# A change to a kernel

A Trainium2 kernel in Tile. Each change is traced through the code before it is run; then its result is given, and at the end why.

## The inputs

From the reference program:

~~~python
D_MODEL = 1024
BATCH = 1
SEQ = 512
DEPTH = 2
GRID_W = 64
CTX_LEN = 256
SSD_HEAD_DIM = 64
SSD_INNER = D_MODEL
SSD_HEADS = SSD_INNER // SSD_HEAD_DIM
SSD_GROUPS = 4
SSD_STATE = 128
SSD_GN = SSD_GROUPS * SSD_STATE
SSD_CONV_W = 5
SSD_CONV_DIM = SSD_INNER + 2 * SSD_GN
SSD_CHUNK = 128
NA_HEAD_DIM = 64
NA_WIDTH = D_MODEL // 2
NA_HEADS = NA_WIDTH // NA_HEAD_DIM
NA_WIN_ROWS = 8
NA_WIN_COLS = 16
DIFF_SUB_DIM = 64
DIFF_HEADS = D_MODEL // (2 * DIFF_SUB_DIM)
Q_BLOCK = 128
ROPE_BASE = 10000.0
D_FF = ((8 * D_MODEL // 3 + 255) // 256) * 256
FFN_CONV_W = 3
ALPHA = (2.0 * DEPTH) ** 0.25
BETA = (8.0 * DEPTH) ** -0.25
LN_EPS = 1e-5
RMS_EPS = 1e-5
N_EVEN = (DEPTH + 1) // 2
N_ODD = DEPTH // 2
HYB_SPLITS = [SSD_INNER, SSD_INNER + SSD_CONV_DIM, SSD_INNER + SSD_CONV_DIM + 2 * SSD_HEADS, SSD_INNER + SSD_CONV_DIM + 2 * SSD_HEADS + NA_WIDTH, SSD_INNER + SSD_CONV_DIM + 2 * SSD_HEADS + 2 * NA_WIDTH]
HYB_OUT = SSD_INNER + NA_WIDTH
~~~

The reference program's inputs, by name, type and shape:

~~~text
x: float32 [1, 512, 1024]
c: float32 [1, 1024]
ctx: float32 [1, 256, 1024]
c_ctx: float32 [1024]
ada_w: float32 [2, 1024, 6144]
ada_b: float32 [2, 6144]
ln1_g: float32 [2, 1024]
ln1_b: float32 [2, 1024]
ln2_g: float32 [2, 1024]
ln2_b: float32 [2, 1024]
ffn_w_up: float32 [2, 1024, 5632]
ffn_conv_w: float32 [2, 3, 5632]
ffn_conv_b: float32 [2, 5632]
ffn_w_down: float32 [2, 2816, 1024]
hyb_w_in: float32 [1, 1024, 4640]
ssd_conv_w: float32 [1, 5, 2048]
ssd_conv_b: float32 [1, 2048]
ssd_a_log: float32 [1, 2, 16]
ssd_dt_bias: float32 [1, 2, 16]
ssd_d: float32 [1, 2, 16]
ssd_norm_w: float32 [1, 1024]
na_rpb: float32 [1, 8, 15, 31]
hyb_w_out: float32 [1, 1536, 1024]
diff_w_in: float32 [1, 1024, 3072]
diff_lambda: float32 [1, 4, 64]
diff_subln_w: float32 [1, 128]
diff_w_out: float32 [1, 1024, 1024]
~~~

## The kernel

This version passes the check below. Parts that the changes do not touch are left out, as marked.

~~~python
import math
from contextlib import ExitStack
from itertools import chain
import numpy as np
import concourse.bass as bass
import concourse.tile as tile
from concourse import mybir
F32 = mybir.dt.float32
F32R = mybir.dt.float32r
I32 = mybir.dt.int32
AF = mybir.ActivationFunctionType
OP = mybir.AluOpType
AX = mybir.AxisListType.X
PSUM = bass.MemoryType.PSUM
DRAM = bass.MemoryType.DRAM
RIGHT = "right"
D = 1024
NX = 512
NCX = 256
NT = NX + NCX
KC = 8
GW = 64
D_FF = 2816
NF = D_FF // 128
H = 16
NEG = -1.0e30
ALPHA = (2.0 * 2) ** 0.25
LN_EPS = 1e-5
RMS_EPS = 1e-5
LAM_INIT = 0.8 - 0.6 * math.exp(-0.3 * 1)
CB_CHUNKS = [(0, 64), (64, 128), (192, 128), (320, 128), (448, 64)]
NA_BLOCKS = [((0, 1), 0, 192), ((1, 2), 64, 256), ((2, 3), 192, 256), ((3, 4), 320, 192)]
LOWER = 0
FR = 0.5
FO0 = 0.0
PREP0 = 3
AFFLOW = 0
GATEH = 2
LOP = 0
XY = 0
ORD = "C"
ZORD = (0, 1, 2)
ENG = ("AAAAAAAA", "DDDD", "PDPD")
class Ring:
    def __init__(self, *seq):
        self.seq, self.n = list(seq), 0
    def tile(self, shape, dtype, name, tag):
        pool, tag = self.seq[self.n % len(self.seq)]
        self.n += 1
        return pool.tile(shape, dtype, name=name, tag=tag)
def emit(tc, T, dbg=None):
# ... lines 52 to 55 left out
    def bcast(name, off, n, parts=128):
        t = T[name]
        return bass.AP(tensor=t.tensor, offset=t.offset + off, ap=[[0, parts], [1, n]])
    def dump(name, src):
        if name in dbg:
            nc.sync.dma_start(dbg[name], src)
    cst = enter(tc.tile_pool(name="cst", bufs=1))
    blk = enter(tc.tile_pool(name="blk", bufs=18))
    rawp = enter(tc.tile_pool(name="rawp", bufs=2))
    arp = enter(tc.tile_pool(name="arp", bufs=2))
    wf = enter(tc.tile_pool(name="wf", bufs=8))
    drp = enter(tc.tile_pool(name="drp", bufs=1, space=DRAM))
    pm2 = enter(tc.tile_pool(name="pm2", bufs=2, space=PSUM))
    MM = [(pm2, "mm")] * 2
    pmm = Ring(*MM)
    def load_c(name, shape, eng=None):
        t = cst.tile(shape, F32, name="c_" + name)
        (eng or nc.gpsimd).dma_start(t, T[name])
        return t
    cond0 = load_c("cond", [128, KC, 2], nc.sync)
    cond = cst.tile([128, KC, 32], F32, name="condp")
# ... lines 77 to 79 left out
    adab = load_c("ada_b", [128, 2, 6, KC], nc.scalar)
    Arow = cst.tile([128, 32], F32, name="Arow")
    nc.scalar.dma_start(Arow, bcast("a_log", 0, 32))
    dtb = cst.tile([128, 32], F32, name="dtb")
    nc.scalar.dma_start(dtb, bcast("dt_bias", 0, 32))
    dsk = cst.tile([128, 2, 16], F32, name="dsk")
    nc.scalar.dma_start(dsk.rearrange("p a b -> p (a b)"), bcast("ssd_d", 0, 32))
    ident, trif, trib, ones = (cons[:, i] for i in range(4))
    modT, biased = {}, set()
    scrM = drp.tile([2, 6, 2, 4, 2, 128], F32, name="scrM")
    W = (wf, "w")
    wring = [W]
    wcount = [0]
    def wchunk(src, shape, gate=None, eng=None):
        n = int(np.prod(shape))
        wp, tag = wring[wcount[0] % len(wring)]
        wcount[0] += 1
        hi = wp.tile([128, 1024], F32R, name="whi", tag=tag)
        lo = wp.tile([128, 1024], F32R, name="wlo", tag=tag)
        raw = rawp.tile([128, 1024], F32, name="raw", tag="raw")
# ... lines 100 to 104 left out
        return [t[:, :n].rearrange("p (a b) -> p a b", a=shape[0]) for t in (hi, lo)]
    def wrows(src, n, shape, eng=None):
        m = shape[0] * shape[1]
        return [wchunk(src[:, m * i:m * i + m], shape, None, eng) for i in range(n)]
    def ada_steps(l, w, h, pool, tag):
        ps = pool.tile([128, 512], F32, name="adaps", tag=tag)
        src = T["ada_w"][l].rearrange("(k p) c -> p k c", p=128)
        for k2 in range(0, KC, 2):
            raw = arp.tile([128, 2, 512], F32, name="araw", tag="ar")
            nc.sync.dma_start(raw, src[:, k2:k2 + 2, 1024 * w + 512 * h:1024 * w + 512 * h + 512])
            for i in range(2):
                for j in range(4):
                    nc.tensor.matmul(ps[32 * j:32 * j + 32, 0:128], cond[:, k2 + i, :], raw[:, i, 128 * j:128 * j + 128],
                                     start=(k2 + i == 0), stop=(k2 + i == KC - 1))
            if k2 < KC - 2:
                yield
        AB = raw[:, 0, 0:128]
        nc.scalar.copy(AB, ps[:, 0:128])
        if (l, w) not in modT:
            modT[l, w] = cst.tile([128, 2, KC], F32, name=f"mod{l}{w}")
        m = modT[l, w][:, :, 4 * h:4 * h + 4]
        for j in range(4):
            nc.sync.dma_start(scrM[l, w, h, j], AB[32 * j:32 * j + 2])
        for s in range(2):
            nc.sync.dma_start(m[:, s], scrM[l, w, h, :, s].rearrange("j p -> p j"))
        yield
    def ada(l, w, h):
        for _ in ada_steps(l, w, h, pmm, "mm"):
            pass
    def ada_first(w, q, pool):
        ps = pna.tile([128, 512], F32, name="adaps", tag="na")
        src = T["ada_w"][0].rearrange("(k p) c -> p k c", p=128)
        for k4 in range(0, KC, 4):
            raw = pool.tile([128, 4, 256], F32, name="araw", tag="st")
            nc.sync.dma_start(raw, src[:, k4:k4 + 4, 1024 * w + 256 * q:1024 * w + 256 * q + 256])
            for i in range(4):
                for j in range(4):
                    nc.tensor.matmul(ps[32 * j:32 * j + 32, 0:64], cond[:, k4 + i, :], raw[:, i, 64 * j:64 * j + 64],
                                     start=(k4 + i == 0), stop=(k4 + i == KC - 1))
        AB = raw[:, 0, 0:64]
        nc.scalar.copy(AB, ps[:, 0:64])
        if (0, w) not in modT:
            modT[0, w] = cst.tile([128, 2, KC], F32, name=f"mod0{w}")
        m = modT[0, w][:, :, 2 * q:2 * q + 2]
        nc.tensor.transpose(ps[0:64, 128:256], AB, ident)
        for r in range(2):
            nc.vector.tensor_copy(m[64 * r:64 * r + 64], ps[0:64, 128 + 32 * r:256].rearrange("p (j x) -> p x j", x=32)[:, 0:2, 0::2])
    def modv(l, w):
        t = modT[l, w]
        if (l, w) not in biased:
            biased.add((l, w))
            nc.vector.tensor_tensor(t, t, adab[:, l, w].unsqueeze(1).to_broadcast([128, 2, KC]), op=OP.add)
        return t
    def mod_params(l, which):
        sh, sc = modv(l, 3 * which), modv(l, 3 * which + 1)
        nc.vector.tensor_scalar(sc, sc, 1.0, None, op0=OP.add)
        return sc, sh
    def fold_ln(l, which, sc, sh):
        g, b = lnp[:, l, which, 0, :], lnp[:, l, which, 1, :]
        for s in range(2):
            t = cst.tile([128, KC], F32, name=f"fl{l}{which}{s}")
            nc.vector.tensor_tensor(t, sc[:, s], b, op=OP.mult)
            nc.vector.tensor_tensor(sh[:, s], sh[:, s], t, op=OP.add)
            nc.vector.tensor_tensor(sc[:, s], sc[:, s], g, op=OP.mult)
    def gate_rows(l, which, s, pool, tag, bufs=None):
        w = 3 * which + 2
        t = arp.tile([128, D], F32, name="grow", tag="ar")
        sm = scrM[l, w, :, :, s].rearrange("h j p -> (h j) p")
        nc.sync.dma_start(t.rearrange("p (a b) -> p a b", b=128), sm.unsqueeze(0).to_broadcast([128, 8, 128]))
        G = pool.tile([128, D], F32, name="G", tag=tag, bufs=bufs)
        nc.sync.dma_start(G, bcast("ada_br", (l * 6 + w) * D, D))
        nc.vector.tensor_tensor(G, G, t, op=OP.add)
        nc.scalar.activation(G, G, AF.Copy, scale=1.0 / ALPHA)
        return G
    def rsqrt_(x, pool):
        y = pool.tile([128, x.shape[1]], F32, name="rsy", bufs=4)
        nc.scalar.activation(y, x, AF.Sqrt)
        nc.vector.reciprocal(y, y)
        return y
    def alloc_u():
        ux = [blk.tile([128, 2, 512], F32R, name="ux", tag="b") for _ in range(KC)]
        uc = [blk.tile([128, 2, 2, 256], F32R, name="uc", tag="b") for _ in range(KC // 2)]
        return ux, uc
    def u_pair(u, kp, hl, tt):
        if tt < 4:
            return u[0][2 * kp + hl][:, :, 128 * tt:128 * tt + 128]
        return u[1][kp][:, hl, :, 128 * (tt - 4):128 * (tt - 4) + 128]
    def u_dst(u, kc, hl, tt):
        return u_pair(u, kc // 2, hl, tt)[:, kc % 2]
    def u_x(u, kc, hl):
        return u[0][kc // 2 * 2 + hl][:, kc % 2]
    def u_c(u, kc, hl):
        return u[1][kc // 2][:, hl, kc % 2]
    PASS = ((0, 0), (0, 1), (1, 0))
    def ct_mm(ps, w, rhs):
        n = len(PASS) * KC
        i = 0
        for kc in range(KC):
            for wi, ui in PASS:
                nc.tensor.matmul(ps, w[wi][:, kc], rhs(kc, ui), start=(i == 0), stop=(i == n - 1))
                i += 1
    def ct_x(ps, w, u, parts=1):
        m = NX // parts
        for o in range(0, NX, m):
            ct_mm(ps[:, o:o + m], w, lambda kc, ui: u_x(u, kc, ui)[:, o:o + m])
    def ct_c(ps, w, u):
        ct_mm(ps, w, lambda kc, ui: u_c(u, kc, ui))
    def tc_mm(ps, w, u, tt):
        n = len(PASS) * KC
        i = 0
        for kc in range(KC):
            for wi, ui in PASS:
                nc.tensor.matmul(ps, u_dst(u, kc, ui, tt), w[kc // 4][wi][:, kc % 4], start=(i == 0), stop=(i == n - 1))
                i += 1
    def evac(y, ps, G, hf, tmp, bs, eng):
        t = tmp.tile([128, 512], F32, name="ev", bufs=2)
        nc.vector.tensor_tensor(t, ps, G[:, 512 * hf:512 * hf + 512], op=OP.mult)
        yh = y[:, 512 * hf:512 * hf + 512]
        eng.tensor_tensor(yh, yh, t, op=OP.add)
        if bs is not None:
            nc.vector.bn_stats(bs[:, hf], yh)
    def add_ps(y, ps, hf, bs):
        yh = y[:, 512 * hf:512 * hf + 512]
        nc.vector.tensor_tensor(yh, yh, ps, op=OP.add)
        if bs is not None:
            nc.vector.bn_stats(bs[:, hf], yh)
    def new_stats(tmp):
        return tmp.tile([128, 2, 6], F32, name="bs", bufs=4)
    def mu_rs(bs, tmp):
        mv = tmp.tile([128, 2], F32, name="mv", bufs=4)
        nc.vector.bn_aggr(mv, bs.rearrange("p a b -> p (a b)"))
        ve = tmp.tile([128, 1], F32, name="ve", bufs=4)
        nc.vector.tensor_scalar(ve, mv[:, 1:2], LN_EPS / (ALPHA * ALPHA), None, op0=OP.add)
        return mv[:, 0:1], rsqrt_(ve, tmp)
    def ln_to_u(y, bs, tt, u, sc, sh, tmp, psp, tag, utag="uf", ubufs=2):
        mu, rs = mu_rs(bs, tmp)
        nb = tmp.tile([128, 1], F32, name="nb", bufs=4)
        nc.vector.scalar_tensor_tensor(nb, mu, -1.0, rs, op0=OP.mult, op1=OP.mult)
        s = 0 if tt < 4 else 1
        for kg in range(2):
            ys = y[:, 512 * kg:512 * kg + 512]
            nc.vector.tensor_scalar(ys, ys, mu, rs, op0=OP.subtract, op1=OP.mult)
            tp = psp.tile([128, 4, 128], F32, name="lntp", tag=tag)
# ... lines 248 to 250 left out
            uf = tmp.tile([128, 4, 128], F32, name="uf", tag=utag, bufs=ubufs)
# ... lines 252 to 266 left out
    def affine(y, gb):
        for c in range(0, D, 256):
            for t, op in zip(gb, (OP.mult, OP.add)):
                nc.gpsimd.tensor_tensor(y[:, c:c + 256], y[:, c:c + 256], t[:, c:c + 256], op=op)
    def gb_rows(l, which, pool, tag=None, bufs=None):
        out = []
        for i, nm in enumerate(("ln_g", "ln_b")):
            t = pool.tile([128, D], F32, name=f"gb{i}", tag=tag or f"gb{i}", bufs=bufs)
            nc.gpsimd.dma_start(t, bcast(nm, (l * 2 + which) * D, D))
            out.append(t)
        return out
    s3 = ExitStack()
    pmm.seq = MM + [(s3.enter_context(tc.tile_pool(name="pm3", bufs=1, space=PSUM)), "mm")]
    hyb = ExitStack()
    pss = hyb.enter_context(tc.tile_pool(name="pss", bufs=3, space=PSUM))
    pna = hyb.enter_context(tc.tile_pool(name="pna", bufs=2, space=PSUM))
    rr = cst.tile([128, 6], F32, name="rr")
    u = alloc_u()
    sc0 = cst.tile([128, 2, KC], F32, name="sc00")
    sh0 = cst.tile([128, 2, KC], F32, name="sh00")
    s0 = ExitStack()
    stp = s0.enter_context(tc.tile_pool(name="stp", bufs=20, side=RIGHT))
    def load_u(h):
# ... lines 290 to 296 left out
        for part, n, s in (("xT", 512, 0), ("cT", 256, 1)):
            raw = stp.tile([128, 2, n], F32, name="xraw", tag="st")
# ... lines 299 to 319 left out
    scrY = drp.tile([6, 128, D], F32, name="scrY")
    scrA = drp.tile([4, 128, NT], F32, name="scrA")
    s1 = ExitStack()
    sp = s1.enter_context(tc.tile_pool(name="sp", bufs=1))
    s2 = ExitStack()
    np_ = s2.enter_context(tc.tile_pool(name="np", bufs=1, side=RIGHT))
    sh6 = [128, 6, 32]
    dsum = sp.tile([128, 16], F32, name="dsum")
    dt = sp.tile(sh6, F32, name="dt")
    acs = sp.tile(sh6, F32, name="acs")
    sd = sp.tile(sh6, F32, name="sd")
    wst = sp.tile(sh6, F32, name="wst")
    FO = [4, 5, 0, 1, 2, 3]
    BO = [5, 4, 3, 2, 1, 0]
    cdk = sp.tile([128, 6, 2, 16], F32, name="cdk")
    scr = drp.tile([4, 6, 2, 4, 128], F32, name="scr")
    ssq = sp.tile([128, 6, 4], F32, name="ssq")
    bg = []
    def fill():
        if bg:
            ada(*bg.pop(0))
    dtc = []
    def dt_dense():
        dps = pss.tile([128, 512], F32, name="dps", tag="ax")
        ct_x(dps[0:32], dtw, u)
        dpc = pss.tile([128, 512], F32, name="dpc", tag="ax")
        ct_c(dpc[0:32, 0:256], dtw, u)
        dtc.append(blk.tile([32, NT], F32, name="dtc", tag="b"))
        nc.scalar.copy(dtc[0][:, 0:512], dps[0:32])
        nc.scalar.copy(dtc[0][:, 512:768], dpc[0:32, 0:256])
    def time_steps():
        tp = pss.tile([128, 6, 32], F32, name="dtp", tag="ax")
        for tt in range(6):
            nc.tensor.transpose(tp[:, tt], dtc[0][:, 128 * tt:128 * tt + 128], ident[0:32, 0:32])
        spt = blk.tile([128, 4, 6, 32], F32, name="spt", tag="b")
        v, e, z, z2 = (spt[:, i] for i in range(4))
        a, cd = z, z2
        nc.vector.tensor_tensor(v, tp, dtb.unsqueeze(1).to_broadcast(sh6), op=OP.add)
# ... lines 358 to 372 left out
        cps = pss.tile(sh6, F32, name="cps", tag="ax")
        nc.tensor.matmul(cps[:, :, 0:16], trif, a[:, :, 0:16], start=True, stop=True)
        nc.tensor.matmul(cps[:, :, 16:32], trib, a[:, :, 16:32], start=True, stop=True)
        tps = pss.tile(sh6, F32, name="tps", tag="ax")
# ... lines 377 to 386 left out
        aT = blk.tile([48, NT], F32, name="aT", tag="b")
        for c0, cn in ((0, 4), (4, 2)):
            ap_ = pss.tile([128, 4, 128], F32, name="aps", tag="ax")
# ... lines 390 to 400 left out
        nc.vector.tensor_tensor(dsum, dsk[:, 0], dsk[:, 1], op=OP.add)
    def conv5(ci, src, n, dst):
        nc.scalar.activation(dst, src, AF.Identity, bias=scw[:, ci, 5:6], scale=scw[:, ci, 2:3])
        for tap in (0, 1, 3, 4):
            d = tap - 2
            lo, hi_ = max(0, -d), n - max(0, d)
            nc.vector.scalar_tensor_tensor(dst[:, lo:hi_], src[:, lo + d:hi_ + d], scw[:, ci, tap:tap + 1], dst[:, lo:hi_],
                                           op0=OP.mult, op1=OP.add)
    def xbc_slab(src, cis, tmp, outs):
        pl, tg = (pss, "ax") if cis[0] == 0 else (pmm, "mm")
        pc = pl.tile([128, 2, 256], F32, name="pc", tag=tg)
        for i, ci in enumerate(cis):
            px = pl.tile([128, 512], F32, name="px", tag=tg)
# ... lines 414 to 416 left out
            o = blk.tile([128, NT], F32, name="xt", tag="b") if tmp else sp.tile([128, NT], F32, name="xc", tag="xc", bufs=4)
            if i == 1 and cis != (8, 12):
                fill()
            conv5(ci, px, 512, o[:, 0:512])
            conv5(ci, pc[:, i], 256, o[:, 512:768])
            nc.scalar.activation(o, o, AF.Silu)
            outs.append(o)
            yield
    def dense_ssd(g):
        BC, X = [], []
        yield from xbc_slab(T["w_bc"][g], (8 + g, 12 + g), False, BC)
        yield from xbc_slab(T["w_x"][g], (2 * g, 2 * g + 1), True, X)
        if g == 0:
            time_steps()
        dense[g] = BC, X
        yield
    def dense_z(g):
        w = wrows(T["w_z"][g], 2, (4, 256))
        for t2 in ZORD:
            pz = pmm.tile([128, 2, 256], F32, name="pz", tag="mm")
            zt = sp.tile([128, 2, 256], F32, name="zs", tag="zs", bufs=3)
            for i in range(2):
                tc_mm(pz[:, i], w, u, 2 * t2 + i)
            nc.scalar.activation(zt, pz, AF.Silu)
            for i in range(2):
                zs[g, 2 * t2 + i] = zt[:, i]
            yield
    def x_rows(g):
        BC, X = dense[g]
        xs = []
        for t2 in range(3):
            p = pna.tile([128, 2, 256], F32, name="xtp", tag="na")
            for i in range(2):
                for j in range(2):
                    tt = 2 * t2 + i
                    nc.tensor.transpose(p[:, i, 128 * j:128 * j + 128], X[j][:, 128 * tt:128 * tt + 128], ident)
            xt = sp.tile([128, 2, 256], F32, name="xs", tag="xs", bufs=4)
            nc.scalar.copy(xt, p)
            xs += [xt[:, 0], xt[:, 1]]
            if XY:
                yield
        rows[g] = BC, xs
        yield
    def ssd_group(g, BC, xs):
        Bc, Cc = BC
        hs = slice(4 * g, 4 * g + 4)
        Bt = sp.tile([128, 6, 128], F32, name="Bt", bufs=1)
        for c0, cn in ((0, 4), (4, 2)):
            p = pss.tile([128, 4, 128], F32, name="btp", tag="ax")
# ... lines 466 to 469 left out
        PVb = [blk.tile([128, 2, 2, 4, 64], F32, name="PV", tag="b") for _ in range(3)]
        PV = [PVb[k // 2][:, k % 2] for k in range(5)]
# ... lines 472 to 474 left out
        def scaled(c, w, name, eng):
            xd = sp.tile([128, 2, 4, 64], F32, name=name, tag="f2", bufs=4)
            eng.tensor_tensor(xd, xs[c].rearrange("p (h q) -> p h q", q=64).unsqueeze(1).to_broadcast(b4),
                              w[:, c, :, hs].unsqueeze(3).to_broadcast(b4), op=OP.mult)
            return xd
        xw = {}
        for k in range(5):
            for c in (FO[k], BO[k]):
                if c not in xw:
                    xw[c] = scaled(c, wsg, "xw", nc.gpsimd)
            p = pss.tile([128, 2, 256], F32, name="Sps", tag="ax")
            nc.tensor.matmul(p[:, 0], Bt[:, FO[k]], xw[FO[k]][:, 0].rearrange("p h q -> p (h q)"), start=True, stop=True)
            nc.tensor.matmul(p[:, 1], Bt[:, BO[k]], xw[BO[k]][:, 1].rearrange("p h q -> p (h q)"), start=True, stop=True)
            pv = PV[k].rearrange("p d h q -> p d (h q)")
            if k == 0:
                nc.scalar.copy(pv, p)
            else:
                nc.gpsimd.tensor_tensor(PV[k], PV[k - 1], cdk[:, k, :, hs].unsqueeze(3).to_broadcast(b4), op=OP.mult)
                nc.vector.tensor_tensor(pv, pv, p, op=OP.add)
            yield
        for c in (4, 5, 0, 1, 2, 3):
            E = blk.tile([128, 2, 4, 128], F32, name="E", tag="b")
            base = scr[g, c].rearrange("d h l -> (d h l)")
            nc.gpsimd.dma_start(E.rearrange("p d h l -> p (d h l)"), base.unsqueeze(0).to_broadcast([128, 1024]))
            nc.gpsimd.affine_select(out=E[:, 0], in_=E[:, 0], pattern=[[0, 4], [1, 128]], compare_op=OP.is_ge,
                                    fill=NEG, base=0, channel_multiplier=-1)
            nc.gpsimd.affine_select(out=E[:, 1], in_=E[:, 1], pattern=[[0, 4], [-1, 128]], compare_op=OP.is_ge,
                                    fill=NEG, base=0, channel_multiplier=1)
# ... lines 503 to 506 left out
            M = E[:, 0]
# ... lines 508 to 510 left out
            gp = pss.tile([128, 512], F32, name="gp", tag="ax")
# ... lines 512 to 514 left out
            op_ = pss.tile([128, 2, 256], F32, name="op", tag="ax")
            t1 = sp.tile([128, 2, 4, 64], F32, name="t1", tag="f2", bufs=4)
# ... lines 517 to 523 left out
            xD = sp.tile([128, 4, 64], F32, name="xD", tag="xD", bufs=2)
            nc.gpsimd.tensor_tensor(xD, xs[c].rearrange("p (h q) -> p h q", q=64),
                                    dsum[:, hs].unsqueeze(2).to_broadcast([128, 4, 64]), op=OP.mult)
            for d in ds_:
                nc.gpsimd.tensor_tensor(xD, xD, t1[:, d], op=OP.add)
            dg = gp[:, 128:384].rearrange("p (h q) -> p h q", q=64)
            for h in range(4):
                nc.tensor.matmul(dg[:, h], M[:, h], xs[c][:, 64 * h:64 * h + 64], start=True, stop=True)
            nc.vector.tensor_tensor(xD, xD, dg, op=OP.add)
            yf = xD.rearrange("p h q -> p (h q)")
            nc.vector.tensor_tensor(yf, yf, zs.pop((g, c)), op=OP.mult)
            nc.gpsimd.dma_start(scrY[c, :, 256 * g:256 * g + 256], yf)
            nc.scalar.activation(t1[:, 0].rearrange("p h q -> p (h q)"), yf, AF.Square, accum_out=ssq[:, c, g:g + 1])
            yield
    def cbm(t, o=0):
        return t[:, o:o + 512].rearrange("p (cb r c) -> p r cb c", cb=8, r=8)
    def nat(t):
        return t[:, 0:512].rearrange("p (r cb c) -> p r cb c", cb=8, r=8)
    def dense_na(p):
        q = np_.tile([128, NT], F32, name="q")
        k = np_.tile([128, NT], F32, name="k")
        v = np_.tile([128, NT], F32, name="v")
        for i, (dst, sc_) in enumerate(((q, 0.125), (k, 1.0), (v, 1.0))):
            w = wchunk(T["w_qkv"][p, i], (KC, 128))
            px = pmm.tile([128, 512], F32, name="px", tag="mm")
            ct_x(px, w, u)
            pc = pmm.tile([128, 512], F32, name="pc", tag="mm")
            ct_c(pc[:, 0:256], w, u)
            for r in range(0, 8, 4):
                nc.scalar.activation(cbm(dst)[:, r:r + 4], nat(px)[:, r:r + 4], AF.Copy, scale=sc_)
            nc.scalar.activation(dst[:, 512:768], pc[:, 0:256], AF.Copy, scale=sc_)
            yield
        fill()
        densen[p] = q, k, v
        yield
    toks = CB_CHUNKS + [(512, 128), (640, 128)]
    HALF = (slice(0, 64), slice(64, 128))
    def split_qk(q, k):
        Kh = [np_.tile([128, NT], F32R, name=f"nKh{e}") for e in range(2)]
        Kl = np_.tile([128, NT], F32R, name="nKl")
        Q = [np_.tile([128, NT], F32R, name=f"nQ{e}") for e in range(2)]
        for e in range(2):
            nc.any.tensor_copy(Kh[e][HALF[e]], k[HALF[e]])
            nc.scalar.copy(Q[e][HALF[e]], q[HALF[e]])
            nc.vector.tensor_tensor(Q[e][HALF[1 - e]], q[HALF[e]], Q[e][HALF[e]].bitcast(F32), op=OP.subtract)
            nc.any.tensor_copy(Kh[e][HALF[1 - e]], Kh[e][HALF[e]].bitcast(F32))
            nc.gpsimd.tensor_tensor(Kl[HALF[e]], k[HALF[e]], Kh[e][HALF[e]].bitcast(F32), op=OP.subtract)
        return Q, Kh, Kl
    def na_unit(Q, Kh, Kl, V, qo, segs, chunks, bias, out, pool, tp_, nb):
        n = sum(m for _, m in segs)
        Ss = []
        for e in range(2):
            S = pool[0].tile([128, 512], F32, name="S", tag=pool[1])
            o = 0
            for k0, m in segs:
                nc.tensor.matmul(S[:, o:o + m], Q[e][:, qo:qo + 128], Kh[e][:, k0:k0 + m], start=True, stop=False)
                nc.tensor.matmul(S[:, o:o + m], Q[e][HALF[e], qo:qo + 128], Kl[HALF[e], k0:k0 + m], start=False, stop=True)
                o += m
            if bias is not None:
                m = segs[0][1]
                nc.vector.tensor_tensor(S[:, 0:m], S[:, 0:m], bias[:, e, 256 - m:256], op=OP.add)
            P = tp_.tile([128, 512], F32, name="P", bufs=nb)
            nm = tp_.tile([128, 2], F32, name="nm", bufs=2 * nb)
            nc.vector.tensor_reduce(nm[:, 0:1], S[:, 0:n], axis=AX, op=OP.max, negate=True)
            nc.scalar.activation(P[:, 0:n], S[:, 0:n], AF.Exp, bias=nm[:, 0:1], accum_out=nm[:, 1:2])
            nc.vector.reciprocal(nm[:, 1:2], nm[:, 1:2])
            nc.vector.tensor_scalar(P[:, 0:n], P[:, 0:n], nm[:, 1:2], None, op0=OP.mult)
            PT = S.rearrange("p (c q) -> p c q", q=128)
            o = 0
            for i, c in enumerate(chunks):
                m = toks[c][1]
                nc.tensor.transpose(PT[0:m, i], P[:, o:o + m], ident)
                o += m
            Pt = tp_.tile([128, 4, 128], F32, name="Pt", bufs=nb)
            i = 0
            while i < len(chunks):
                m = toks[chunks[i]][1]
                j = i
                while j < len(chunks) and toks[chunks[j]][1] == m:
                    j += 1
                nc.any.tensor_copy(Pt[0:m, i:j], PT[0:m, i:j])
                i = j
            Ss.append((S, Pt))
        av = Ss[0][0][:, 0:128]
        for e in range(2):
            hp = HALF[e]
            for i, c in enumerate(chunks):
                m = toks[c][1]
                nc.tensor.matmul(av[hp], V[0:m, c, hp], Ss[e][1][0:m, i], start=(i == 0), stop=(i == len(chunks) - 1))
        out(av)
    def na_pair(p, q, k, v, pools, tp_=None, nb=2):
        tp_ = tp_ or np_
        QK = split_qk(q, k)
        V = np_.tile([128, 7, 128], F32, name="V")
        for grp in ((1, 2, 3, 5), (6, 0, 4)):
            tp = pna.tile([128, 4, 128], F32, name="vtp", tag="na")
# ... lines 620 to 626 left out
        def out(o, av):
            at_ = np_.tile([128, 128], F32, name="att", bufs=2)
            nc.scalar.copy(at_, av)
            nc.sync.dma_start(scrA[p, :, o:o + 128], at_)
        for b in range(4):
            chunks, k0, nl = NA_BLOCKS[b]
            bt = tp_.tile([128, 2, 256], F32, name="bt", bufs=nb // 2)
            nc.sync.dma_start(bt, T["na_bias"][p, b])
            na_unit(*QK, V, 128 * b, [(k0, nl), (512, 256)], chunks + (5, 6), bt,
                    lambda av: out(128 * b, av),
                    pools[b % len(pools)], tp_, nb)
            yield
        for t in range(2):
            na_unit(*QK, V, 512 + 128 * t, [(512, 256)], (5, 6), None,
                    lambda av: out(512 + 128 * t, av), pools[t % len(pools)], tp_, nb)
            yield
    def run(gens, filler=(), lower=LOWER):
        filler = iter(filler)
        gens = list(gens)
        i = 0
        while gens:
            for g in list(gens):
                if next(g, g) is g:
                    gens.remove(g)
            i += 1
            p = tc.cur_priority
            tc.cur_priority = p + lower
            if int(i * FR + FO0) > int((i - 1) * FR + FO0):
                next(filler, None)
            tc.cur_priority = p
        for _ in filler:
            pass
    dt_dense()
    PNA = (pna, "na")
    dense, densen, rows, zs = {}, {}, {}, {}
    bg[:] = [(0, w, h) for w in (2, 4, 3, 5) for h in range(2)]
    for _ in chain(*([dense_ssd(0), x_rows(0)] if ORD == "A" else [dense_ssd(0), dense_z(0), x_rows(0)])):
        pass
    for g in range(4):
        gens = [ssd_group(g, *rows[g])]
        if g > 0:
            gens.append(na_pair(g - 1, *densen[g - 1], [PNA]))
        fl = []
        for o in {"A": "zdxn", "B": "dnxz", "C": "dxnz", "D": "dznx", "E":"dzxn", "F": "dnzx"}[ORD]:
            if o == "z" and (ORD == "A" or g < 3):
                fl.append(dense_z(g if ORD == "A" else g + 1))
            if o == "n":
                fl.append(dense_na(g))
            if o in "dx" and g < 3:
                fl.append((dense_ssd if o == "d" else x_rows)(g + 1))
        run(gens, chain(*fl))
    N = densen[3]
    while bg:
        fill()
    ssr = sp.tile([128, 6], F32, name="ssr")
    nc.vector.tensor_reduce(ssr, ssq, axis=AX, op=OP.add)
# ... lines 683 to 686 left out
    op4 = s4.enter_context(tc.tile_pool(name="op4", bufs=1))
    s5 = ExitStack()
    np2 = s5.enter_context(tc.tile_pool(name="np2", bufs=1))
    nw = op4.tile([128, D], F32, name="nw")
# ... lines 691 to 693 left out
    G = [gate_rows(0, 0, s, op4, f"G{s}") for s in range(2)]
    acts, atts, Yt = {}, {}, {}
    def prep_y(tt):
        yr = arp.tile([128, D], F32, name="yr", tag="ar")
        nc.sync.dma_start(yr, scrY[tt])
        nc.vector.scalar_tensor_tensor(yr, yr, rr[:, tt:tt + 1], nw, op0=OP.mult, op1=OP.mult)
        acts[tt] = [blk.tile([128, KC, 128], F32R, name=f"act{i}", tag="b") for i in range(2)]
        for kg in range(2):
            tp = pss.tile([128, 4, 128], F32, name="ytp", tag="ax")
            for q in range(4):
                nc.tensor.transpose(tp[:, q], yr[:, 512 * kg + 128 * q:512 * kg + 128 * q + 128], ident)
            ks = slice(4 * kg, 4 * kg + 4)
            nc.scalar.copy(acts[tt][0][:, ks], tp)
            nc.vector.tensor_tensor(acts[tt][1][:, ks], tp, acts[tt][0][:, ks].bitcast(F32), op=OP.subtract)
    def prep_att(p):
        ar_ = op5.tile([128, NT], F32, name="ar", bufs=2)
        nc.sync.dma_start(ar_, scrA[p])
        atts[p] = [op5.tile([128, NT], F32R, name=f"att{p}{i}") for i in range(2)]
        hi, lo = atts[p]
        for r in range(0, 8, 4):
            hr, ar = nat(hi)[:, r:r + 4], cbm(ar_)[:, r:r + 4]
            nc.scalar.copy(hr, ar)
            nc.vector.tensor_tensor(nat(lo)[:, r:r + 4], ar, hr.bitcast(F32), op=OP.subtract)
        nc.scalar.copy(hi[:, 512:768], ar_[:, 512:768])
        nc.vector.tensor_tensor(lo[:, 512:768], ar_[:, 512:768], hi[:, 512:768].bitcast(F32), op=OP.subtract)
    def load_res(tt):
        Yt[tt] = blk.tile([128, D], F32, name="y", tag="b")
        nc.sync.dma_start(Yt[tt], T["x_tc"][128 * tt:128 * tt + 128])
    def out_y():
        for hf in range(2):
            w = [wchunk(T["w_out"][hf, s], (2, 512)) for s in range(3)]
            for tt in range(6):
                ps = pmm.tile([128, 512], F32, name="po", tag="mm")
                m = 0
                for kt in range(6):
                    for wi, ui in PASS:
                        nc.tensor.matmul(ps, acts[tt][ui][:, kt], w[kt // 2][wi][:, kt % 2], start=(m == 0), stop=(m == 17))
                        m += 1
                evac(Yt[tt], ps, G[0 if tt < 4 else 1], hf, op4, None, nc.gpsimd)
                yield
    def out_att():
# ... lines 735 to 737 left out
        for tt in range(6):
            bs = new_stats(op4)
            for hf in range(2):
                ps = pmm.tile([128, 512], F32, name="po", tag="mm")
# ... lines 742 to 757 left out
    op5 = s2.enter_context(tc.tile_pool(name="op5", bufs=1, side=RIGHT))
    wx2 = s2.enter_context(tc.tile_pool(name="wx2", bufs=4, side=RIGHT))
# ... lines 760 to 768 left out
    six = enter(tc.tile_pool(name="six", bufs=2, side=RIGHT))
    def ffn(l, u, Y, with_ctx, u_next, last, close, pieces=()):
        n = NT if with_ctx else NX
        sR = ExitStack()
        fR = sR.enter_context(tc.tile_pool(name=f"fR{l}", bufs=1, side=RIGHT))
        acts = {}
        fcw = fR.tile([128, 2 * NF, 4], F32, name="fcw")
        nc.sync.dma_start(fcw, T["fcw"][:, l])
        def conv3(ci, src, m, dst):
            f = fcw[:, ci]
            nc.scalar.activation(dst, src, AF.Identity, bias=f[:, 3:4], scale=f[:, 1:2])
            for tap in (0, 2):
                d = tap - 1
                lo, hi_ = max(0, -d), m - max(0, d)
                nc.vector.scalar_tensor_tensor(dst[:, lo:hi_], src[:, lo + d:hi_ + d], f[:, tap:tap + 1], dst[:, lo:hi_],
                                               op0=OP.mult, op1=OP.add)
        def up(j, parts):
            hv = []
            if with_ctx:
                pc = pmm.tile([128, 2, 256], F32, name="fpc", tag="mm")
            for i in range(2):
                w = wchunk(T["w_up"][l, j, i], (KC, 128))
                px = pmm.tile([128, 512], F32, name="fpx", tag="mm")
                ct_x(px, w, u, parts)
                o = fR.tile([128, n], F32, name=f"cv{i}", tag=f"cv{i}", bufs=2)
                conv3(j + NF * i, px, 512, o[:, 0:512])
                hv.append(o)
                if with_ctx:
                    ct_c(pc[:, i], w, u)
                    conv3(j + NF * i, pc[:, i], 256, o[:, 512:768])
            val, gt = hv
            nc.scalar.activation(gt, gt, AF.Silu)
            nc.vector.tensor_tensor(val, val, gt, op=OP.mult)
            if not with_ctx or j % 6 < 4:
                at_ = fR.tile([128, 2, n], F32R, name="fact", bufs=4 if with_ctx else 6)
            else:
                at_ = six.tile([128, 2, n], F32R, name="fact", tag="six")
            nc.scalar.copy(at_[:, 0], val)
            nc.gpsimd.tensor_tensor(at_[:, 1], val, at_[:, 0].bitcast(F32), op=OP.subtract)
            acts[j] = at_
        def down(gs):
# ... lines 810 to 813 left out
            for tt in range(n // 128):
                bs = new_stats(fL) if tail else None
                for hf in range(2):
                    ps = pd.tile([128, 512], F32, name="pdn", tag="ax")
# ... lines 818 to 845 left out
        NG = NF // 2
        up(0, 2)
        up(1, 2)
        close()
        sL = ExitStack()
        fL = sL.enter_context(tc.tile_pool(name=f"fL{l}", bufs=1))
        if last:
            pmm.seq = MM + [(sL.enter_context(tc.tile_pool(name="pm3", bufs=1, space=PSUM)), "mm")]
        pd = sL.enter_context(tc.tile_pool(name=f"pd{l}", bufs=3, space=PSUM))
        pt = sL.enter_context(tc.tile_pool(name=f"pt{l}", bufs=2, space=PSUM))
        G = [gate_rows(l, 1, s, fL, f"G{s}") for s in range(2 if with_ctx else 1)]
        steps = (x for p in pieces for x in ada_steps(*p, pt, "lt"))
        def bgstep(n):
            for _ in range(n):
                next(steps, None)
        if not pieces:
            wring[:] = [W, W, W, W, (arp, "ar")]
        for gi in range(1, NG):
            up(2 * gi, 2 if gi < 2 else 1)
# ... lines 865 to 878 left out
    def close_hyb():
        s4.close()
        hyb.close()
# ... lines 882 to 884 left out
    def d_v(hp):
        w = wrows(T["w_dv"][hp], 2, (4, 256), nc.gpsimd if hp == 0 and LOP else None)
        V = six.tile([128, 6, 256], F32, name="dV", tag="six")
        for tt in range(6):
            pv = pmm.tile([128, 512], F32, name="pv", tag="mm")
            tc_mm(pv[:, 0:256], w, u, tt)
            nc.scalar.copy(V[:, tt], pv[:, 0:256])
            yield V
    def take(gen, n):
        for _ in range(n):
            v = next(gen)
        return v
    V = take(d_v(0), 6)
    sL.close()
    sR.close()
    pmm.seq = MM
    s3.close()
    s6 = ExitStack()
    pax = s6.enter_context(tc.tile_pool(name="dax", bufs=2, space=PSUM))
    pS = s6.enter_context(tc.tile_pool(name="dS", bufs=2, space=PSUM))
    s7 = ExitStack()
    dp = s7.enter_context(tc.tile_pool(name="dp", bufs=1))
    rope = dp.tile([128, 2, NX], F32, name="rope")
    nc.sync.dma_start(rope, T["rope"])
    lamt = dp.tile([128, 4, 64], F32, name="lamt", tag="qraw", bufs=2)
    nc.sync.dma_start(lamt.rearrange("p a b -> p (a b)"), bcast("lam", 0, 256))
    lp = dp.tile([128, 2, 64], F32, name="lp", tag="dsq", bufs=2)
    ls = dp.tile([128, 2], F32, name="ls")
    nlam = dp.tile([128, 1], F32, name="nlam")
# ... lines 914 to 919 left out
    dss = dp.tile([128, 8, 4], F32, name="dss")
    ds0 = dp.tile([128, 8, 4], F32, name="ds0")
    rso = dp.tile([128, 8, 4], F32, name="rso")
    def rot(px, scale, r):
        raw = dp.tile([128, NX], F32, name="qraw", tag="qraw", bufs=2)
        nc.scalar.activation(raw, px, AF.Copy, scale=scale)
        sw = dp.tile([128, NX], F32, name="qsw", tag="qsw", bufs=1)
        for b in range(4):
            s = b ^ 1
            nc.scalar.dma_start(sw[32 * b:32 * b + 32], raw[32 * s:32 * s + 32])
        nc.vector.tensor_tensor(r, raw, rope[:, 0], op=OP.mult)
        nc.gpsimd.tensor_tensor(sw, sw, rope[:, 1], op=OP.mult)
        nc.vector.tensor_tensor(r, r, sw, op=OP.add)
    def d_qk(h):
        w = wchunk(T["w_dqk"][h, 1], (KC, 128))
        pk = pmm.tile([128, 512], F32, name="pk", tag="mm")
        ct_x(pk, w, u, 2 if h < 2 else 1)
        rk = dp.tile([128, NT], F32, name="rk", bufs=1)
        rot(pk, 1.0, rk[:, 0:NX])
        pc = pmm.tile([128, 512], F32, name="dpc", tag="mm")
# ... lines 940 to 942 left out
        pq = pmm.tile([128, 512], F32, name="pq", tag="mm")
        ct_x(pq, w, u, 2 if h < 2 else 1)
        Kh = [dp.tile([128, NT], F32R, name=f"Kh{e}", bufs=2) for e in range(2)]
        Kl = dp.tile([128, NT], F32R, name="Kl", bufs=2)
# ... lines 947 to 950 left out
        rq = dp.tile([128, NX], F32, name="rq", tag="rq", bufs=1)
        rot(pq, 0.125, rq)
        Q = [dp.tile([128, NX], F32R, name=f"Q{e}", bufs=2) for e in range(2)]
# ... lines 954 to 957 left out
    def d_head(h, Q, Kh, Kl, V, filler=()):
        filler = iter(filler)
        ob = dp.tile([128, 4, 128], F32, name="ob", bufs=3)
        for tt in range(4):
            ts = slice(128 * tt, 128 * tt + 128)
            Ss = [pS.tile([128, 1024], F32, name="dSp", tag="S") for e in range(2)]
# ... lines 964 to 971 left out
            sums = (ds0[:, h, tt:tt + 1], dp.tile([128, 1], F32, name="ds1", bufs=4))
            for e in range(2):
                nm = dp.tile([128, 1], F32, name="dnm", bufs=6)
                nc.vector.tensor_reduce(nm, Ss[e][:, 0:768], axis=AX, op=OP.max, negate=True)
                P = dp.tile([128, NT], F32, name="dP", bufs=4)
# ... lines 977 to 982 left out
            At = dp.tile([128, 6, 128], F32, name="At", bufs=2)
            for c0, cn in ((0, 4), (4, 2)):
                tp = pax.tile([128, 4, 128], F32, name="atp", tag="ax")
# ... lines 986 to 988 left out
            o = pax.tile([128, 512], F32, name="avp", tag="ax")
            for c in range(6):
                nc.tensor.matmul(o[:, 0:128], At[:, c], V[:, c, 128 * (h % 2):128 * (h % 2) + 128], start=(c == 0), stop=(c == 5))
            sq = dp.tile([128, 128], F32, name="dsq", tag="dsq", bufs=2)
# ... lines 993 to 995 left out
        for _ in filler:
# ... lines 997 to 1000 left out
    def d_prep(h, obs=None):
# ... lines 1002 to 1010 left out
        for i in range(2):
            if obs:
                ob = obs[i]
            else:
                ob = (blk if h else dp).tile([128, 4, 128], F32, name="ob", tag="b" if h else "ob", bufs=None if h else 3)
                nc.sync.dma_start(ob, scrO[h + i])
            nc.vector.tensor_tensor(ob, ob, rso[:, h + i].unsqueeze(2).to_broadcast([128, 4, 128]), op=OP.mult)
            at_ = blk.tile([128, 2, 512], F32R, name="dact", tag="b")
            tp = (pax if h == 6 else pmm).tile([128, 512], F32, name="otp", tag="ax" if h == 6 else "mm")
# ... lines 1020 to 1025 left out
    def d_out(hs, acts, wr=W, last=False):
# ... lines 1027 to 1030 left out
        for tt in range(4):
            bs = new_stats(dp) if last else None
            for hf in range(2):
                ps = pmm.tile([128, 512], F32, name="dpo", tag="mm")
# ... lines 1035 to 1044 left out
    scrO = drp.tile([8, 128, 4, 128], F32, name="scrO")
    qn = d_qk(0)
    if GATEH < 0:
        G = gate_rows(1, 0, 0, arp, "ar")
    obs = []
    filler, acts = (), []
    for h in range(8):
# ... lines 1052 to 1063 left out
        if h % 2 == 1:
            V = Vn
        if h == GATEH:
            G = gate_rows(1, 0, 0, arp, "ar")
# ... lines 1068 to 1079 left out
    u5 = ([blk.tile([128, 2, 512], F32R, name="u5", tag="b") for k in range(KC)], None)
    for _ in d_out((4, 5, 6, 7), acts + d_prep(6, obs), W, True):
# ... lines 1082 to 1086 left out
    pmm.seq = MM + [(pax, "ax")] * 2
# ... lines 1088 to 1091 left out
def _tiles(w, cols):
    k = w.shape[0] // 128
    return w[:, cols].reshape(k, 128, len(cols)).transpose(1, 0, 2)
def _consts():
    p = np.arange(128)
    s, l = p[:, None], p[None, :]
    c = np.zeros((128, 4, 128), np.float32)
    c[:, 0] = s == l
    c[:, 1] = s <= l
    c[:, 2] = s >= l
    c[:, 3] = 1.0
    return c
def _rope():
    t = np.arange(NX)
    inv = np.float32(10000.0) ** (-np.arange(16, dtype=np.float32) / np.float32(16))
    row = (t // GW).astype(np.float32)
    col = (t % GW).astype(np.float32)
    ang = np.concatenate([row[:, None] * inv, col[:, None] * inv], axis=-1)
    cos, sin = np.cos(ang).T, np.sin(ang).T
    r = np.zeros((128, 2, NX), np.float32)
    for b in range(4):
        r[32 * b:32 * b + 32, 0] = cos
        r[32 * b:32 * b + 32, 1] = -sin if b % 2 == 0 else sin
    return r
# ... lines 1116 to 1119 left out
        _, k0, nl = NA_BLOCKS[b]
# ... lines 1121 to 1131 left out
def prep(inp):
    f = {k: np.asarray(v) for k, v in inp.items()}
    A = {}
# ... lines 1135 to 1160 left out
    ar = np.arange
# ... lines 1162 to 1173 left out
    FLAT = {"w_z": 1, "w_x": 2, "w_bc": 2, "w_qkv": 2, "w_out": 2, "w_up": 3, "w_dqk": 2, "w_dv": 1}
# ... lines 1175 to 1178 left out
def kernel(**inputs):
# ... lines 1180 to 1183 left out
    T = {}
    for k, a in arrays.items():
        T[k] = nc.dram_tensor("in_" + k, a.shape, mybir.dt.from_np(a.dtype), kind="ExternalInput").ap()
    T["out"] = nc.dram_tensor("out_0", (NX, D), F32, kind="ExternalOutput").ap()
# ... lines 1188 to 1192 left out
~~~

## The check

Each version is built for the chip and then run in the instruction-level simulator with its race detector on. The run must end, and the outputs must be finite and agree with the reference within bounds. A version can fail by a data race, a semaphore race, a deadlock, NaN or inf, wrong values, a read of memory that it has not written, or a refusal by the build. The simulator fills memory that was never written with NaN and refuses most reads of bytes that still belong to an earlier tile. Tile gives a tile its slot at its first write; tiles of one tag take their slots in the order in which the code first writes them, while other ready work may be reordered; a deadlock over slots is found when the kernel is built. The race detector takes semaphore waits and drains, with what follows from them, as order. Queue order serves between TensorE's matmuls and transposes, except in the row-tile case below; on another engine it does not order a compute instruction's write after an earlier compute instruction's read, whatever the distance. It also counts as data races, when nothing orders them, two engines on one PSUM bank and 32-partition quadrant, reads included; two matmuls from different row tiles of one tiling mode into one bank and quadrant; and two Pool instructions in which different Q7 cores both read or both write the same 16 partitions, the cores being counted from each operand's start partition. A wait on an engine's compute instruction covers its earlier compute instructions. Most reads of SBUF or PSUM bytes last written under another tensor's name are refused, padding included.

## Change 1, to the kernel above

~~~diff
--- before.py
+++ after.py
@@ -31,6 +31,13 @@
 CB_CHUNKS = [(0, 64), (64, 128), (192, 128), (320, 128), (448, 64)]
 NA_BLOCKS = [((0, 1), 0, 192), ((1, 2), 64, 256), ((2, 3), 192, 256), ((3, 4), 320, 192)]
 LOWER = 0
+W5 = 1
+EP = (0, 1, 1, 2)
+DE = (0, 0, 0, 0)
+DY = (0, 0, 0, 0)
+NB = 3
+FR3 = 0.5
+LOW3 = 0
 FR = 0.5
 FO0 = 0.0
 PREP0 = 3
@@ -86,6 +93,8 @@
     nc.scalar.dma_start(dsk.rearrange("p a b -> p (a b)"), bcast("ssd_d", 0, 32))
     ident, trif, trib, ones = (cons[:, i] for i in range(4))
     modT, biased = {}, set()
+    def conds(l, w):
+        return 1 if l == 1 and w > 1 else 2
     scrM = drp.tile([2, 6, 2, 4, 2, 128], F32, name="scrM")
     W = (wf, "w")
     wring = [W]
@@ -128,6 +137,36 @@
         for s in range(2):
             nc.sync.dma_start(m[:, s], scrM[l, w, h, :, s].rearrange("j p -> p j"))
         yield
+    def ada_dve(l, w, h, accp, pool, pstag, **atag):
+        ns = conds(l, w)
+        acc = accp.tile([128, 2, 512], F32, name="acc", **atag)
+        src = T["ada_w"][l].rearrange("(k p) c -> p k c", p=128)
+        for k2 in range(0, KC, 2):
+            raw = arp.tile([128, 2, 512], F32, name="araw", tag="ar")
+            nc.sync.dma_start(raw, src[:, k2:k2 + 2, 1024 * w + 512 * h:1024 * w + 512 * h + 512])
+            for i in range(2):
+                for s in range(ns):
+                    cs = cond[:, k2 + i, s:s + 1]
+                    if k2 + i == 0:
+                        nc.vector.tensor_scalar(acc[:, s], raw[:, i], cs, None, op0=OP.mult)
+                    else:
+                        nc.vector.scalar_tensor_tensor(acc[:, s], raw[:, i], cs, acc[:, s], op0=OP.mult, op1=OP.add)
+            if k2 < KC - 2:
+                yield
+        ps = pool.tile([128, 512], F32, name="adaps", tag=pstag)
+        for s in range(ns):
+            for j in range(4):
+                nc.tensor.matmul(ps[32 * j:32 * j + 32, 128 * s:128 * s + 128], ones[:, 0:32], acc[:, s, 128 * j:128 * j + 128],
+                                 start=True, stop=True)
+        AB = raw[:, 0, 0:128 * ns]
+        nc.scalar.copy(AB, ps[:, 0:128 * ns])
+        if (l, w) not in modT:
+            modT[l, w] = cst.tile([128, ns, KC], F32, name=f"mod{l}{w}")
+        for j in range(4):
+            nc.sync.dma_start(scrM[l, w, h, j, 0:ns], AB[32 * j:32 * j + 1].rearrange("p (s c) -> p s c", s=ns))
+        for s in range(ns):
+            nc.sync.dma_start(modT[l, w][:, s, 4 * h:4 * h + 4], scrM[l, w, h, :, s].rearrange("j p -> p j"))
+        yield
     def ada(l, w, h):
         for _ in ada_steps(l, w, h, pmm, "mm"):
             pass
@@ -153,7 +192,7 @@
         t = modT[l, w]
         if (l, w) not in biased:
             biased.add((l, w))
-            nc.vector.tensor_tensor(t, t, adab[:, l, w].unsqueeze(1).to_broadcast([128, 2, KC]), op=OP.add)
+            nc.vector.tensor_tensor(t, t, adab[:, l, w].unsqueeze(1).to_broadcast([128, conds(l, w), KC]), op=OP.add)
         return t
     def mod_params(l, which):
         sh, sc = modv(l, 3 * which), modv(l, 3 * which + 1)
@@ -161,7 +200,7 @@
         return sc, sh
     def fold_ln(l, which, sc, sh):
         g, b = lnp[:, l, which, 0, :], lnp[:, l, which, 1, :]
-        for s in range(2):
+        for s in range(sc.shape[1]):
             t = cst.tile([128, KC], F32, name=f"fl{l}{which}{s}")
             nc.vector.tensor_tensor(t, sc[:, s], b, op=OP.mult)
             nc.vector.tensor_tensor(sh[:, s], sh[:, s], t, op=OP.add)
@@ -419,8 +458,8 @@
                 fill()
             conv5(ci, px, 512, o[:, 0:512])
             conv5(ci, pc[:, i], 256, o[:, 512:768])
+            outs.append(o)
             nc.scalar.activation(o, o, AF.Silu)
-            outs.append(o)
             yield
     def dense_ssd(g):
         BC, X = [], []
@@ -477,6 +516,18 @@
             eng.tensor_tensor(xd, xs[c].rearrange("p (h q) -> p h q", q=64).unsqueeze(1).to_broadcast(b4),
                               w[:, c, :, hs].unsqueeze(3).to_broadcast(b4), op=OP.mult)
             return xd
+        Es = {}
+        def load_E(c):
+            E = blk.tile([128, 2, 4, 128], F32, name="E", tag="b")
+            base = scr[g, c].rearrange("d h l -> (d h l)")
+            (nc.sync if DE[g] else nc.gpsimd).dma_start(E.rearrange("p d h l -> p (d h l)"), base.unsqueeze(0).to_broadcast([128, 1024]))
+            nc.gpsimd.affine_select(out=E[:, 0], in_=E[:, 0], pattern=[[0, 4], [1, 128]], compare_op=OP.is_ge,
+                                    fill=NEG, base=0, channel_multiplier=-1)
+            nc.gpsimd.affine_select(out=E[:, 1], in_=E[:, 1], pattern=[[0, 4], [-1, 128]], compare_op=OP.is_ge,
+                                    fill=NEG, base=0, channel_multiplier=1)
+            Es[c] = E
+        for c in FO[:EP[g]]:
+            load_E(c)
         xw = {}
         for k in range(5):
             for c in (FO[k], BO[k]):
@@ -493,13 +544,9 @@
                 nc.vector.tensor_tensor(pv, pv, p, op=OP.add)
             yield
         for c in (4, 5, 0, 1, 2, 3):
-            E = blk.tile([128, 2, 4, 128], F32, name="E", tag="b")
-            base = scr[g, c].rearrange("d h l -> (d h l)")
-            nc.gpsimd.dma_start(E.rearrange("p d h l -> p (d h l)"), base.unsqueeze(0).to_broadcast([128, 1024]))
-            nc.gpsimd.affine_select(out=E[:, 0], in_=E[:, 0], pattern=[[0, 4], [1, 128]], compare_op=OP.is_ge,
-                                    fill=NEG, base=0, channel_multiplier=-1)
-            nc.gpsimd.affine_select(out=E[:, 1], in_=E[:, 1], pattern=[[0, 4], [-1, 128]], compare_op=OP.is_ge,
-                                    fill=NEG, base=0, channel_multiplier=1)
+            if c not in Es:
+                load_E(c)
+            E = Es.pop(c)
             for d in range(2):
                 for h in range(4):
                     i = 16 * d + 4 * g + h
@@ -532,7 +579,7 @@
             nc.vector.tensor_tensor(xD, xD, dg, op=OP.add)
             yf = xD.rearrange("p h q -> p (h q)")
             nc.vector.tensor_tensor(yf, yf, zs.pop((g, c)), op=OP.mult)
-            nc.gpsimd.dma_start(scrY[c, :, 256 * g:256 * g + 256], yf)
+            (nc.sync if DY[g] else nc.gpsimd).dma_start(scrY[c, :, 256 * g:256 * g + 256], yf)
             nc.scalar.activation(t1[:, 0].rearrange("p h q -> p (h q)"), yf, AF.Square, accum_out=ssq[:, c, g:g + 1])
             yield
     def cbm(t, o=0):
@@ -640,7 +687,7 @@
             na_unit(*QK, V, 512 + 128 * t, [(512, 256)], (5, 6), None,
                     lambda av: out(512 + 128 * t, av), pools[t % len(pools)], tp_, nb)
             yield
-    def run(gens, filler=(), lower=LOWER):
+    def run(gens, filler=(), lower=LOWER, FR=FR):
         filler = iter(filler)
         gens = list(gens)
         i = 0
@@ -659,7 +706,9 @@
     dt_dense()
     PNA = (pna, "na")
     dense, densen, rows, zs = {}, {}, {}, {}
-    bg[:] = [(0, w, h) for w in (2, 4, 3, 5) for h in range(2)]
+    bg[:] = [(0, w, h) for w in ((2, 4, 3) if W5 else (2, 4, 3, 5)) for h in range(2)]
+    late = bg[2 * NB:]
+    del bg[2 * NB:]
     for _ in chain(*([dense_ssd(0), x_rows(0)] if ORD == "A" else [dense_ssd(0), dense_z(0), x_rows(0)])):
         pass
     for g in range(4):
@@ -674,7 +723,9 @@
                 fl.append(dense_na(g))
             if o in "dx" and g < 3:
                 fl.append((dense_ssd if o == "d" else x_rows)(g + 1))
-        run(gens, chain(*fl))
+        if g == 3:
+            fl += [ada_steps(*p, pmm, "mm") for p in late]
+        run(gens, chain(*fl), LOW3 if g == 3 else LOWER, FR3 if g == 3 else FR)
     N = densen[3]
     while bg:
         fill()
@@ -844,8 +895,13 @@
                     dump(f"h2_{tt}", Y[tt])
                 tc.cur_priority = p
         NG = NF // 2
+        a5 = chain(*[ada_dve(0, 5, h, six, pmm, "mm", tag="six") for h in range(2)]) if with_ctx and W5 else iter(())
         up(0, 2)
+        for _ in range(4):
+            next(a5, None)
         up(1, 2)
+        for _ in a5:
+            pass
         close()
         sL = ExitStack()
         fL = sL.enter_context(tc.tile_pool(name=f"fL{l}", bufs=1))
@@ -854,7 +910,7 @@
         pd = sL.enter_context(tc.tile_pool(name=f"pd{l}", bufs=3, space=PSUM))
         pt = sL.enter_context(tc.tile_pool(name=f"pt{l}", bufs=2, space=PSUM))
         G = [gate_rows(l, 1, s, fL, f"G{s}") for s in range(2 if with_ctx else 1)]
-        steps = (x for p in pieces for x in ada_steps(*p, pt, "lt"))
+        steps = (x for p in pieces for x in ada_dve(*p, fL, pt, "lt"))
         def bgstep(n):
             for _ in range(n):
                 next(steps, None)
~~~

### Trace

1. The diff, hunk by hunk.
- Constants `W5=1`, `EP=(0,1,1,2)`, `DE`, `DY` all 0, `NB=3`, `FR3=0.5`, `LOW3=0`.
- `conds(l, w)`: 1 for layer 1 with w>1, else 2.
- New `ada_dve`: tile `acc` [128,2,512] fp32, `raw` on tag "ar", PSUM `ps`, `AB`, `scrM`, `modT`.
- `modv` broadcasts to `conds`; `fold_ln` loops over `sc.shape[1]`.
- `xbc_slab`: `outs.append(o)` moves above the Silu.
- `load_E`: up to 2 `E` tiles of tag "b" (18 slots) are written before the state loop.
- The chunk loop pops `Es`; the `scrY` store picks its queue by `DY`.
- `run` takes `FR`; `bg` loses w=5; `late`; `run` arguments for g=3.
- `ffn`: `a5` runs `ada_dve(0,5,h)` with tag "six" (2 slots) and `pmm`; `steps` uses `ada_dve` with `fL` and `pt`.

2. Inert hunks. `bg` has 6 entries and `2*NB` = 6, so `late` is empty. `LOW3`, `FR3` equal `LOWER`, `FR`. With `DE` and `DY` zero both DMAs stay on `nc.gpsimd`. The `outs.append` move only reorders Python. `fill()` is guarded by `if bg`, so two fewer entries cost nothing.

3. Arithmetic of `ada_dve`. Trip k2=0, i=0 writes `acc[:, s] = raw[:,0]*cond[:,0,s]`; this is the first write for each s<ns. Trips up to k2=6, i=1 add the terms for k=1..7. So `acc[p,s,c]` is the sum over k of `W[128k+p,c]*cond[p,k,s]`. The matmul with `ones[:, 0:32]` sums over p into partitions 32j..32j+31, columns 128s..128s+127. In `ada_steps`, row 32j+s held the same sum, with column s of `cond` as condition s. The values agree. Operands are fp32 SBUF tiles starting at partition 0, with a [128,1] pointer scalar: legal on VectorE.

4. Does `start=True` on all 8 matmuls damage a result? The Trainium skill, PSUM — Partial Sum Buffer, says a first matmul clears the written-bits of bank and quadrant, not the data. s=1 clears the bits of s=0's columns, but `start=True, stop=True` means nothing accumulates afterwards. All matmuls contract 128 rows from partition 0, so they differ in column tile only, not row tile. `nc.scalar.copy(AB, ps[:, 0:128*ns])` reads 256 columns on 128 partitions, all written for ns=2; for ns=1 it reads 128.

5. `AB = raw[:, 0, 0:128*ns]` overwrites the last `raw`, which VectorE read; it is one tile, so the write-after-read is tracked. The store `AB[32j:32j+1]` as [1, ns, 128] steps 128 elements inside a 1024-element row, so it stays in the partition. It matches `scrM[l,w,h,j,0:ns]`, [ns,128] contiguous, in element count and order. The reload reads `scrM[l,w,h,:,s]` for s<ns only, after four stores to that tile.

6. Who reads the unwritten s=1 of layer 1, w>1? `gate_rows(1, 0, 0, ...)` reads w=2, s=0. In `ffn`, `range(2 if with_ctx else 1)` gives s=0 for the layer without context, w=5. `modT[1,3]`, `modT[1,4]` have shape [128,1,8]; `ln_to_u` uses `s = 0 if tt < 4 else 1`, and `d_out` runs `tt in range(4)`. `u5` has no context part. Layer 1, w=0,1 keep ns=2. The body of `ln_to_u` and the `mod_params` calls are left out. The printed readers stay on s=0.

7. `scrM[0,5]` now comes from `a5`. Each `ada_dve` yields at k2=0,2,4 and at the end: 4 yields. `range(4)` completes h=0; `for _ in a5` completes h=1. `gate_rows(0,1,s)` reads w=5 after `close()`, later than both. The yield count equals that of `ada_steps`, so `bgstep` counts are unchanged.

8. Slots in `a5`. Tag "six": acc(h=0), acc(h=1), 4096 bytes each. `up(0)` and `up(1)` have j%6<4, so they use `fR`; the first "six" `fact` is j=4, [128,2,768] = 6144 bytes, which sets the size of the slot. Each `acc` is released by its 8 matmuls, which wait on no later tile. Tag "ar" (2 slots): every `raw` is released by VectorE reads or the `scrM` stores. `pmm.seq` holds pm2, pm2, pm3. up(0) takes pc=pm2, px=pm2, px=pm3 or a rotation; `ps` of h=0 follows, shifting the ring by one. In up(1), pc is first written after the first px and lives across the second; any rotation puts at most two of the three on pm2 "mm", which has 2 slots, and one on pm3. Earlier tiles drain without these. No cycle forms.

9. `acc` in `fL`: no tag, `bufs=1`, one slot of 4096 bytes. The next piece's first write waits for the previous matmuls, which need a "lt" slot (2 slots). `ps` is now short-lived, where `ada_steps` held it over four yields, so PSUM pressure falls. The "ar" `raw` of a piece is consumed before each yield except the last, as before. SBUF grows by 4 KiB per partition during layer 0's FFN. There `cst`, `blk` (18×4 KiB = 72), `rawp` 8, `arp` 8, `wf` 32, `six` 12, `fR` about 37 and `fL` are live: about 169 KiB plus `cst` and `fL`. `fL` holds 8 KiB of `G` plus tiles in `down`, which is left out. The total cannot be formed; room near 208 KiB is plausible but not shown.

10. Early `E` on tag "b". `u` holds 12 of 18 slots through the hybrid phase. `PVb` takes 3. `dense_ssd(g+1)` takes 2 `xt`. Order within a group with g=1: `load_E(4)` writes E first, then PV[0] at k=0. Filler steps fall on iterations 2, 4, 6, 8, 10: BC slabs at 2 and 4, `xt` at 6 and 8, the end of `dense_ssd` at 10, the release of `xt` by `x_rows` at 12. PVb tiles are first written at k=0, 2, 4. At k=4: 12+3+1 = 16. Iteration 6 adds one `xt`: 17 at most. Iterations 8 to 11: 12+3+2+1 = 18, which is the peak the old code also had. g=2 is the same. For g=3 the filler is `dense_na(3)` alone, with no "b" tile: 12+3+2 = 17. The previous group's PV and E are released by work earlier in program order, and `xt` of this group by `x_rows`, run before the group. `dtc`, `spt`, `aT` belong to `time_steps`, and EP[0]=0. The count stays within 18.

11. Data for early E: `scr[g, c]` is written in `time_steps`, before group 0; those lines are left out. `affine_select` on `E` and `scaled` on `xd` are Pool neighbours on separate tiles, both starting at partition 0, so between these two each core keeps its own 16 partitions. `FO[:2]` = 4, 5 are the first chunks popped.

12. Forecast. No fault is certain on the printed lines. The possible ones, in the order met: a refusal for SBUF space from the 4 KiB `acc` in `fL`, then a slot deadlock on tag "b", which the count of 18 excludes. The riskiest new access is the partial `scrM`/`modT` of layer 1, closed by `range(2 if with_ctx else 1)` and `range(sc.shape[1])`. The version is expected to pass.

Verdict before the run: it passes the check (chance of passing: 70 in 100).

### Result

The version passed the check.

## Why change 1 passed

A near version deadlocked:

~~~text
DeadlockException: Deadlock detected!
Tile araw_7298 (needed by I-7299, InstDMACopy from kernel.py::140) is waiting for a slot of tag 'ar' of pool 'arp' (bufs=2); all of that tag's slots are held by araw_7286, araw_7292.
Tile acc_7285 (needed by I-7288, InstTensorScalarPtr from kernel.py::145) is waiting for a slot of tag 'b' of pool 'blk' (bufs=18); all of that tag's slots are held by uc_6481, uc_6482, uc_6483, uc_6484, ux_6473, ux_6474, ux_6475, ux_6476, ux_6477, ux_6478, ux_6479, ux_6480, y_5809, y_5811, y_5813, y_5815, y_5817, y_5819.
[cut]
~~~

From that version to this one (the hunks that bear on the fault; 8 others are left out):

~~~diff
--- before.py
+++ after.py
@@ -878,5 +896,5 @@
                 tc.cur_priority = p
         NG = NF // 2
-        a5 = chain(*[ada_dve(0, 5, h, blk, pmm, "mm", tag="b") for h in range(2)]) if with_ctx and W5 else iter(())
+        a5 = chain(*[ada_dve(0, 5, h, six, pmm, "mm", tag="six") for h in range(2)]) if with_ctx and W5 else iter(())
         up(0, 2)
         for _ in range(4):
~~~

The weakest place was the slot for `acc` in `a5`, and `ada_dve(0, 5, h, six, pmm, "mm", tag="six")` keeps it right. The rule comes from the check: a tile gets its slot at its first write, and tiles of one tag are first written in code order.

The near version passed `blk` and `tag="b"`. Its message lists the holders of all 18 slots: 4 `uc`, 8 `ux` and 6 `y`. So `acc_7285` got none. `araw_7286` and `araw_7292` are likely the first two weight loads, whose readers write `acc`. They kept both "ar" slots and blocked `araw_7298`.

The message is cut before the cycle closes. The likely edge is in the code. `u` is freed only after the last `up`. Later `up` calls take `pmm` tiles that the code writes after `adaps`, whose matmuls read `acc`.

Tag "six" has 2 slots, and `a5` needs two `acc` tiles of 4096 bytes. The first printed user of the tag after them is `fact` at j=4, since `j % 6 < 4` sends j=0..3 to `fR`. Each `acc` is freed by its 8 matmuls, which need nothing written later. The earlier kernel had no `acc`: `ada_steps` summed in PSUM. A chip run: not run.

The trace in hindsight. Step 8 decided it: two free "six" slots, released by matmuls that wait on no later tile. Step 12 ranked the partial `scrM`/`modT` riskiest, but the near run broke at the pool of `acc`.

Step 9 has two false remarks, neither bearing on the outcome. "held it over four yields": three, at k2=0, 2, 4; the copy out of `ps` precedes the fourth. "consumed before each yield except the last": the `scrM` stores from `AB` also precede the last yield. Step 10 misplaces `dtc`: `dt_dense` allocates and writes it, and `time_steps` reads it; both still run before group 0, so its count stands.

The pass settles the SBUF space doubt of step 9. It also shows that tag "b" does not deadlock, though it does not measure the peak of 18 in step 10. Steps 6, 9 and 11 rested on left-out lines (`ln_to_u`, `down`, `time_steps`).

To carry over. When a new scratch tile joins a shared tag, count that tag's live holders at the tile's first write. If they fill its slots, check that at least one is released by work that does not stand behind the new tile's consumers by data or in any tag's write order.
